# A change to a kernel

A Trainium2 kernel in Tile. Each change is traced through the code before it is run; then its result is given, and at the end why.

## The inputs

From the reference program:

~~~python
D_MODEL = 1024
BATCH = 1
SEQ = 1024
DEPTH = 2
N_MIXERS = 2
N_ATTN_LAYERS = (DEPTH + 1) // 2
N_REC_LAYERS = DEPTH // 2
HEAD_DIM = 64
N_HEADS = D_MODEL // HEAD_DIM
N_KV_HEADS = 2
GROUP = N_HEADS // N_KV_HEADS
ATTN_WIDTH = N_HEADS * HEAD_DIM
KV_WIDTH = N_KV_HEADS * HEAD_DIM
ATTN_IN = 2 * ATTN_WIDTH + 2 * KV_WIDTH
WINDOW = 128
ATTN_BLOCK = 128
ROPE_THETA = 500000.0
ROPE_DIM = HEAD_DIM // 4
REC_HEADS = 8
REC_KEY_DIM = 128
REC_VALUE_DIM = D_MODEL // REC_HEADS
FORGET_DIM = REC_HEADS * REC_KEY_DIM
REC_WIDTH = REC_HEADS * REC_VALUE_DIM
REC_IN = 2 * FORGET_DIM + 2 * REC_WIDTH
REC_CHUNK = 32
NORM_EPS = 1e-6
kernel_name = "hybrid_swa_sink_hgrn2_interleaved"
_drawn_inputs = setup_inputs
def setup_inputs(seed: int = 0) -> dict:
    key = jax.random.key(seed)
    ks = jax.random.split(key, 16)
    f32 = jnp.float32
    x = jax.random.normal(ks[0], (BATCH, SEQ, D_MODEL), f32)
    offsets = jax.random.randint(ks[1], (BATCH, 1), 0, 4096, dtype=jnp.int32)
    positions = offsets + jnp.arange(SEQ, dtype=jnp.int32)[None, :]
    pre_norm_w = 1.0 + 0.02 * jax.random.normal(ks[2], (DEPTH, D_MODEL), f32)
    post_norm_w = 1.0 + 0.02 * jax.random.normal(ks[3], (DEPTH, D_MODEL), f32)
    attn_w_in = jax.random.normal(ks[4], (N_ATTN_LAYERS, D_MODEL, ATTN_IN), f32) * D_MODEL ** -0.5
    attn_b_in = 0.02 * jax.random.normal(ks[5], (N_ATTN_LAYERS, ATTN_IN), f32)
    attn_sinks = 0.5 * jax.random.normal(ks[6], (N_ATTN_LAYERS, N_HEADS), f32)
    attn_w_out = jax.random.normal(ks[7], (N_ATTN_LAYERS, ATTN_WIDTH, D_MODEL), f32) * ATTN_WIDTH ** -0.5
    attn_b_out = 0.02 * jax.random.normal(ks[8], (N_ATTN_LAYERS, D_MODEL), f32)
    rec_w_in = jax.random.normal(ks[9], (N_REC_LAYERS, D_MODEL, REC_IN), f32) * D_MODEL ** -0.5
    rec_lb_logits = 0.5 * jax.random.normal(ks[10], (DEPTH, FORGET_DIM), f32)
    rec_gnorm_w = 1.0 + 0.02 * jax.random.normal(ks[11], (N_REC_LAYERS, REC_VALUE_DIM), f32)
    rec_w_out = jax.random.normal(ks[12], (N_REC_LAYERS, REC_WIDTH, D_MODEL), f32) * REC_WIDTH ** -0.5
    return {"x": x, "positions": positions, "pre_norm_w": pre_norm_w, "post_norm_w": post_norm_w,
            "attn_w_in": attn_w_in, "attn_b_in": attn_b_in, "attn_sinks": attn_sinks,
            "attn_w_out": attn_w_out, "attn_b_out": attn_b_out, "rec_w_in": rec_w_in,
            "rec_lb_logits": rec_lb_logits, "rec_gnorm_w": rec_gnorm_w, "rec_w_out": rec_w_out}
def setup_inputs(seed=0):
    import zlib
    import numpy as np
    out = dict(_drawn_inputs(seed))
    spreads = {}
    factors = {'post_norm_w': 2.861, 'attn_sinks': 5.794, 'rec_gnorm_w': 4.678}
    for name, (base, spread) in spreads.items():
        noise = np.random.default_rng([zlib.crc32(name.encode()), seed]).standard_normal(out[name].shape)
        drawn = base * np.exp(spread * noise) if base else spread * noise
        out[name] = __import__('jax').numpy.asarray(drawn.astype(out[name].dtype))
    for name, factor in factors.items():
        out[name] = (out[name] * factor).astype(out[name].dtype)
    return out
~~~

## The kernel

This version passes the check below. Parts that the changes do not touch are left out, as marked.

~~~python
import numpy as np
import concourse.bass as bass
from concourse import mybir
F32 = mybir.dt.float32
F32R = mybir.dt.float32r
BF16 = mybir.dt.bfloat16
I32 = mybir.dt.int32
U8 = mybir.dt.uint8
AF = mybir.ActivationFunctionType
ALU = mybir.AluOpType
AX = mybir.AxisListType
PSUM = bass.MemoryType.PSUM
DRAM = bass.MemoryType.DRAM
P = 128
T = 1024
D = 1024
# ... lines 17 to 55 left out
def emit(tc, I, out):
# ... lines 57 to 65 left out
    with top:
# ... lines 67 to 69 left out
        dp = top.enter_context(tc.tile_pool(name="dram", bufs=1, space=DRAM))
# ... lines 71 to 74 left out
        tz, td, sd = [[dp.tile([4 * P, 512], F32, name=f"{n}{i}") for i in range(4)] for n in ("tz", "td", "sd")]
# ... lines 76 to 85 left out
        def hp():
            return tc.high_priority(offset=HP)
# ... lines 88 to 91 left out
        QZ, QO = (100, 108, 104, 112), (120, 128, 116, 124)
        SRC, INTO, E = [I["w"][i] for i in range(100)], {}, {}
        def entries(name, src, into=None):
            E[name] = len(SRC)
            for k in range(4):
                if into is not None:
                    INTO[len(SRC)] = (k, *into)
                SRC.append(I["w"][src + k] if isinstance(src, int) else src[k * P:(k + 1) * P, :])
        for e in (("z1", QZ[0]), ("zS3", sd[0], (1, 1)), ("z7", tz[0]), ("zS2", sd[1], (0, 2)), ("z6", tz[1]), ("z4", tz[2]),
                  ("zS1", sd[2], (1, 3)), ("z5", tz[3]), ("zS4", sd[3], (0, 4)), ("z3", QZ[3]), ("z2", QZ[2]),
                  ("o1", QO[0]), ("o7", td[0]), ("o6", td[1]), ("o4", td[2]), ("o5", td[3]), ("o3", QO[3]), ("o2", QO[2])):
# ... lines 103 to 105 left out
        W = {"phase": 0, "pos": 0, "bank": 0, "plan": [], "split": 0, "fetch": 0, "left": {}, "place": {}, "dmas": {}, "split_ins": {}, "free": list(zip(whi, wlo))}
# ... lines 107 to 126 left out
        def advance(end=NS):
            while W["split"] < end:
# ... lines 129 to 142 left out
                with ExitStack() if W["plan"] else hp():
# ... lines 144 to 169 left out
        def mm(shape=(P, 512), tag="mm"):
            if W["plan"]:
# ... lines 172 to 174 left out
        def product(ps, k, stat, mov, first=0, last=NK - 1):
            (sh, sl), (mh, ml) = stat, mov
            for i, (a, b) in enumerate(((sh, mh), (sh, ml), (sl, mh))):
                W["mm"] = pe.matmul(ps, a, b, start=(k == first and i == 0), stop=(k == last and i == 2),
                                    skip_group_check=first is None)
            W["pos"] += 1
            while W["plan"] and W["plan"][0][0] <= W["pos"]:
                W["plan"].pop(0)[1]()
        def later(d, f, block=99):
            W["plan"].append((W["pos"] + d, f, block))
            W["plan"].sort(key=lambda e: e[0])
# ... lines 186 to 193 left out
        def proj_nat(first, t, c0=0, c1=512, tag="mm"):
            ps = mm((P, c1 - c0), tag)
            c = slice((t % 4) * P, (t % 4 + 1) * P)
# ... lines 197 to 209 left out
        def row_rstd(pool, xt, junk=None):
            if junk is None:
# ... lines 212 to 215 left out
        def norm_rows(pool, xt, hn, r=None):
            v.tensor_scalar(hn, xt, row_rstd(pool, xt) if r is None else r, None, op0=ALU.mult)
# ... lines 218 to 233 left out
        def xt_load(dst, k, half):
            sy.dma_start(dst[:, k, :], I["xt"][k * P:(k + 1) * P, half * 512:(half + 1) * 512])
# ... lines 236 to 246 left out
        def rope_tables(sp, cosT, sinT, cosK, tK):
# ... lines 248 to 252 left out
            def neg_frac(x):
                t = t1 if x is t0 else t1[:, 0, :]
# ... lines 255 to 279 left out
            def tables(half):
                cs = slice(half * 512, (half + 1) * 512)
# ... lines 282 to 284 left out
            def key_rows(half):
                cs = slice(half * 512, (half + 1) * 512)
                nc.gpsimd.tensor_scalar(cosK[:, cs], cosT[:, cs], cst[:, C_MK:C_MK + 1], cst[:, C_MK + 1:C_MK + 2],
                                        op0=ALU.mult, op1=ALU.add)
            def for_keys():
                m32 = sp.tile([P, M_L], I32, name="m32")
                nc.sync.dma_start(m32, I["msk"][:, :M_L])
# ... lines 292 to 299 left out
        def layer0():
# ... lines 301 to 314 left out
            def scaled(ps, half, t=None):
                if half:
                    return ps
                if t is None:
# ... lines 319 to 323 left out
            def q_unit(g, ct, half, ps=None, at=None, sc=None):
                if ps is None:
                    ps = proj_feat(q_first(g, ct), half)
                with hp():
                    b = bias(2 + 4 * g + ct)
                    cs = slice(half * 512, (half + 1) * 512)
                    if sc is None:
                        sc = scaled(ps, half)
                    ps = sc
                    if at is None:
# ... lines 334 to 337 left out
                    hs = slice(8 * g, 8 * g + 8)
                    own = lambda x: ql if ql is not None else x.bitcast(F32R)
                    if ct == 0:
                        qf = qp.tile([P, 512], F32, tag="th", bufs=3, name="qf") if half else ps
                        tB = qp.tile([P, 512], F32, tag="th", bufs=3, name="qtB")
                        nc.scalar.activation(qf, ps, AF.Identity, bias=b)
                        for o, i in ((0, 64), (64, 0)):
                            v.tensor_tensor(tB[o:o + 64], qf[i:i + 64], sinT[o:o + 64, cs], op=ALU.mult)
                        v.tensor_tensor(qf, qf, cosT[:, cs], op=ALU.mult)
                        v.tensor_tensor(qf, qf, tB, op=ALU.add)
                        nc.scalar.activation(qh, qf, AF.Copy)
                        ql = own(qf)
                        v.tensor_tensor(ql, qf, qh.bitcast(F32), op=ALU.subtract)
# ... lines 351 to 359 left out
            with pool("start", "right") as sp:
# ... lines 361 to 370 left out
                def x_load(j, half):
                    t = half * 4 + j
                    sy.dma_start(rows[half][j], I["x"][t * P:(t + 1) * P, :])
# ... lines 374 to 391 left out
                with tc.high_priority(offset=1000):
# ... lines 393 to 458 left out
                def k_unit(half):
                    cs = slice(half * 512, (half + 1) * 512)
# ... lines 461 to 466 left out
                    for o in range(4):
                        s1, s2 = slice(32 * o, 32 * o + 8), slice(32 * (o ^ 1), 32 * (o ^ 1) + 8)
                        s3 = slice(64 * (o % 2), 64 * (o % 2) + 8)
# ... lines 470 to 483 left out
                def v_unit(half, ps=None, sc=None):
                    if ps is None:
                        ps = proj_feat(0, half)
                    with hp():
                        ps = scaled(ps, half) if sc is None else sc
# ... lines 489 to 529 left out
            with pool("att", "right") as ap:
# ... lines 531 to 558 left out
                def scores(g, b, par):
# ... lines 560 to 571 left out
                    for hp in range(2):
# ... lines 573 to 577 left out
                        dst = sm[:, hp * 2:hp * 2 + 2, :P]
                        if b > 0:
                            nc.scalar.activation(dst, ps[:, :, 64:64 + P], AF.Copy)
                        src = ps[:, :, :nkk].rearrange("p i (u c) -> p i u c", c=64)[:, :, ::-3 if b else -1, :]
                        mk = msk[:, :P] if b else msk[:, P:]
                        v.copy_predicated(dst.rearrange("p i (u c) -> p i u c", c=64),
# ... lines 584 to 596 left out
                def turned(g, b, par):
# ... lines 598 to 606 left out
                    for l, src in enumerate((pTh, pTl)):
                        if b > 0:
                            r = slice(64 - 64 * l, 128 - 64 * l)
                            nc.gpsimd.affine_select(mY[r, :, :64], src[64:, :, :64].bitcast(F32), [[0, 4], [-1, 64]],
                                                    ALU.is_gt, 0.0, base=0, channel_multiplier=1)
                        r = slice(64 * l, 64 * l + 64)
# ... lines 613 to 649 left out
                def at_once(f, *a):
                    with tc.high_priority(offset=2000):
# ... lines 652 to 659 left out
                def g_split(half, p0=0, p1=8):
                    assert half or not any(e[2] < 8 + 4 for e in W["plan"])
# ... lines 662 to 674 left out
                while W["plan"]:
                    W["plan"].pop(0)[1]()
# ... lines 677 to 681 left out
        def out0_consts(ka):
            bout = [ka.tile([P, 512], F32, tag="qh", bufs=2, name=f"bout{i}") for i in range(2)]
            for i in range(2):
                nc.sync.dma_start(bout[i], I["bc"][0:1, i * 512:(i + 1) * 512].to_broadcast([P, 512]))
# ... lines 686 to 697 left out
        def output0(o, fp, vo1):
            a21 = {}
            def sums(k, half, pt, scale):
                a1, a2 = vo1[:, k % 4, :], vo1[:, 4 + k % 4, :]
                r = slice(k % 4 * P, k % 4 * P + P)
# ... lines 703 to 717 left out
            nc.sync.dma_start(wpost, I["bc"][1:2, :].to_broadcast([P, D]))
# ... lines 719 to 722 left out
            def row(t):
# ... lines 724 to 727 left out
                nc.sync.dma_start(xr, I["x"][t * P:(t + 1) * P, :])
                xn = xns[t] = fp.tile([P, D], F32, tag="xn", bufs=2, name="xn")
                for i, yh in enumerate((o["y"][t], y)):
                    cs = slice(i * 512, (i + 1) * 512)
# ... lines 732 to 749 left out
        def mixer1(fast, vo, rp, p1z):
            def i_unit(c, t):
                ps = proj_nat(52 if c == 0 else 76, t)
                nc.scalar.activation(vo[c][:, t, :], ps, AF.Copy)
            m32 = rp.tile([P, M_N - M_L], I32, tag="S", name="m32")
            nc.sync.dma_start(m32, I["msk"][:, M_L:])
            msk = rp.tile([P, M_N - M_L], U8, name="msk")
# ... lines 757 to 759 left out
            def qf_unit(h, isf, half):
                ps = proj_feat(60 + 4 * h + 2 * isf + 8 * (h // 4), half)
                cs = slice(half * 512, (half + 1) * 512)
                if (h, isf) not in qfk:
                    if isf and fast:
                        qfk[h, 1] = Fs[h % 2]
                    else:
                        qfk[h, isf] = rp.tile([P, T], F32, tag="qf"[isf], bufs=2 if isf else nb3, name="qf")
                dst = qfk[h, isf][:, cs]
                if not isf:
                    sg = rp.tile([P, 512], F32, tag="sg", bufs=2, name="sg")
                    nc.scalar.activation(sg, ps, AF.Sigmoid)
                    v.tensor_tensor(dst, ps, sg, op=ALU.mult)
                else:
                    if (h, 2) not in qfk:
                        qfk[h, 2] = rp.tile([P, T], F32, tag="k", bufs=nb3, name="kk")
                    kk = qfk[h, 2][:, cs]
                    lb, ol = lbt[:, 1, h:h + 1], lbt[:, 0, h:h + 1]
                    nc.scalar.activation(dst, ps, AF.Sigmoid)
                    nc.scalar.activation(kk, ps, AF.Sigmoid, scale=-1.0)
                    nc.gpsimd.tensor_scalar(dst, dst, ol, lb, op0=ALU.mult, op1=ALU.add)
                    nc.gpsimd.tensor_scalar(kk, kk, ol, 1.0, op0=ALU.mult, op1=ALU.mult)
            def scores_tree(X, F, Y):
                sc = rp.tile([P, 8, P], F32, tag="sc", bufs=2, name="sc")
                for b4 in range(2):
                    ps = pp.tile([P, 4, P], F32, tag="s", name="pss")
                    for i in range(4):
                        cs = slice((b4 * 4 + i) * P, (b4 * 4 + i + 1) * P)
# ... lines 788 to 792 left out
                for l in range(7):
# ... lines 794 to 798 left out
                    for c in range(8):
                        bs = slice(c * (64 // n), (c + 1) * (64 // n))
                        nc.tensor.matmul(ps[:, c, :], Y[:, c * P:(c + 1) * P], Xv[:, bs, 1, :], start=True, stop=True)
                    dst = sc.rearrange("p c (b two n) -> p c b two n", two=2, n=n)[:, :, :, 1, :]
                    mk = msk[:, 64 * l:64 * (l + 1)].rearrange("p (b n) -> p b n", n=n)
                    v.copy_predicated(dst, mk.unsqueeze(1).to_broadcast([P, 8, 64 // n, n]),
# ... lines 805 to 809 left out
                    nt = rp.tile([P, nb], F32, tag=f"tot{l}", name="tot")
# ... lines 811 to 813 left out
            if fast:
                scs = [rp.tile([P, 8, P], F32, name=f"sc{i}") for i in range(2)]
                F1 = rp.tile([P, T], F32, name="F1")
                E1 = rp.tile([P, T], F32, name="E1")
                Fs = [rp.tile([P, T + 16], F32, name=f"gate{i}") for i in range(2)]
                def zeros():
# ... lines 820 to 822 left out
            def scores_block(h, Q, F, K):
# ... lines 824 to 826 left out
                U = rp.tile([P, T], F32, tag="U", name="U")
                V = rp.tile([P, T], F32, tag="V", name="V")
# ... lines 829 to 834 left out
                tt = rp.tile([P, 6, 32], F32, tag="tt", bufs=2, name="tt")
# ... lines 836 to 846 left out
                nc.gpsimd.tensor_copy(M2[:, :, 1, :], Q2[:, :, 1, :])
                nc.gpsimd.tensor_copy(N2[:, :, 0, :], K2[:, :, 0, :])
                v.tensor_tensor(N2[:, :, 1, :], K2[:, :, 1, :], r2, op=ALU.mult)
                v.tensor_tensor(Q2[:, :, 1, :], Q2[:, :, 1, :], e1, op=ALU.mult)
                nc.gpsimd.tensor_tensor(K2[:, :, 0, :], K2[:, :, 0, :], e2, op=ALU.mult)
                X, Y = Q, K
                ps = pp.tile([P, 8, 32], F32, tag="s", name="psd")
                for c in range(8):
                    for o in range(0, P, 32):
                        cs = slice(c * P + o, c * P + o + 32)
                        nc.tensor.matmul(ps[o:o + 32, c, :], V[:, cs], U[:, cs], start=True, stop=True)
                for o in range(0, P, 32):
                    r = slice(o, o + 32)
                    mk = msk[r, M_D - M_L + o:M_D - M_L + o + 32]
                    v.copy_predicated(sc[r, :, r], mk.unsqueeze(1).to_broadcast([32, 8, 32]), ps[r])
                ps = pp.tile([P, 4, 32], F32, tag="s", name="pss")
                for c in range(8):
                    for j in range(2):
                        o, q = c * P + 64 * j, 64 * j + 32 * (c % 2)
                        nc.tensor.matmul(ps[q:q + 32, c // 2, :], Y[:, o:o + 32], X[:, o + 32:o + 64], start=True, stop=True)
                for o in (0, 64):
                    for q in range(2):
                        nc.scalar.activation(sc[o:o + 32, q::2, o + 32:o + 64], ps[o + 32 * q:o + 32 * q + 32], AF.Copy)
                for n, tot in ((32, t32), (64, t64)):
                    Xv, Yv = blk(X, n), blk(Y, n)
                    nb = T // (2 * n)
                    tv = tot.rearrange("p (b two) -> p b two", two=2)
                    v.tensor_tensor(Xv[:, :, 1, :], Xv[:, :, 1, :], tv[:, :, 0:1].to_broadcast([P, nb, n]), op=ALU.mult)
                    nc.gpsimd.tensor_tensor(Yv[:, :, 0, :], Yv[:, :, 0, :], tv[:, :, 1:2].to_broadcast([P, nb, n]),
                                            op=ALU.mult)
                    if n == 32:
                        ps = pp.tile([P, 4, 64], F32, tag="s", name="psq")
                        for c in range(8):
                            for o in (0, 32):
                                q = 64 * (c % 2) + o
                                nc.tensor.matmul(ps[q:q + 32, c // 2, :], Y[:, c * P + o:c * P + o + 32],
                                                 X[:, c * P + 64:(c + 1) * P], start=True, stop=True)
                        for q in range(2):
                            nc.scalar.activation(sc[:64, q::2, 64:], ps[64 * q:64 * q + 64], AF.Copy)
                return sc, X, Y, t128
            def rec(h):
                vt = vo[h // 4]
                hc = slice((h % 4) * P, (h % 4 + 1) * P)
                ins = (qfk[h, 0], qfk[h, 1], qfk[h, 2])
                sc, X, Y, tot = scores_block(h, *ins) if fast else scores_tree(*ins)
                yn = rp.tile([P, 8, P], F32, tag="yn", name="yn")
                S = rp.tile([P, 8, P], F32, tag="S", name="S")
                for b4 in range(2):
                    pt = pp.tile([P, 4, P], F32, tag="t", name="pst")
                    for i in range(4):
                        c = b4 * 4 + i
                        nc.tensor.transpose(pt[:, i, :], Y[:, c * P:(c + 1) * P], ident)
                    nc.scalar.activation(yn[:, b4 * 4:b4 * 4 + 4, :], pt, AF.Copy)
                    pk = pp.tile([P, 4, P], F32, tag="o", name="psk")
                    for i in range(4):
                        c = b4 * 4 + i
                        if c < 7:
                            nc.tensor.matmul(pk[:, i, :], yn[:, c, :], vt[:, c, hc], start=True, stop=True)
                    for i in range(4):
                        c = b4 * 4 + i
                        if c == 0:
                            v.tensor_copy(S[:, 1, :], pk[:, 0, :])
                        elif c < 7:
                            v.scalar_tensor_tensor(S[:, c + 1, :], S[:, c, :], tot[:, c:c + 1], pk[:, i, :],
                                                   op0=ALU.mult, op1=ALU.add)
                ss = rp.tile([P, 8], F32, tag="oss", bufs=2, name="oss")
                for b4 in range(2):
                    po = pp.tile([P, 4, P], F32, tag="o", name="pso")
                    for i in range(4):
                        c = b4 * 4 + i
                        nc.tensor.matmul(po[:, i, :], sc[:, c, :], vt[:, c, hc], start=True, stop=(c == 0))
                        if c > 0:
                            nc.tensor.matmul(po[:, i, :], X[:, c * P:(c + 1) * P], S[:, c, :], start=False, stop=True)
                    for i in range(4):
                        jk = rp.tile([P, P], F32, tag="jk", name="jk")
                        nc.scalar.activation(jk, po[:, i, :], AF.Square, scale=P ** -0.5,
                                             accum_out=ss[:, b4 * 4 + i:b4 * 4 + i + 1])
                    r = rstd_of(rp, ss[:, b4 * 4:b4 * 4 + 4], 4)
                    v.tensor_tensor(vt[:, b4 * 4:b4 * 4 + 4, hc], po, r.unsqueeze(2).to_broadcast([P, 4, P]), op=ALU.mult)
            QF = [(0, 0), (1, 0), (0, 1), (1, 1)]
# ... lines 927 to 957 stand in the diff
                return [F1, E1] + [a.rearrange("p a b -> p (a b)") for a in scs]
            return [rp.tile([P, D], F32, tag="sc", bufs=2, name="xr") for i in range(2)]
        def next_phase():
            W["phase"] += 1
            advance()
        def part(ps, left, e, t, more, cols=(0, 512)):
            c = slice(t * P, (t + 1) * P)
            for k in range(4):
                hi, lo = left[k]
                product(ps, k, (hi[:, c], lo[:, c]), weight(E[e], k, *cols), None if more else 0, 3)
                used(E[e] + k)
        def quad(k0, half):
            return [act[k0 + k, half] for k in range(4)]
        def first_part(t, dst):
            ps = mm()
            part(ps, quad(0, 0), "z1", t, False)
            nc.scalar.activation(dst, ps, AF.Copy)
        def final1(vo, fp, p1z, spare):
            def pair(tag, bufs=1):
                x = fp.tile([P, 2, 512], F32, tag=tag, bufs=bufs, name="pair")
                return [x[:, i, :] for i in range(2)]
            (z3, u30), (u31, u32), (u33, p10), (p11, p12) = (pair(t, 3) for t in ("q", "k", "q", "k"))
            p13 = spare.pop()[:, :512]
            wpost = fp.tile([P, D], F32, tag="q", bufs=3, name="wpost1")
            xrb = [fp.tile([P, D], F32, tag="k", bufs=3, name="xr")] + spare
            p1z.append(z3)
            u3, p1 = [u30, u31, u32, u33], [p10, p11, p12, p13]
            sgs = [fp.tile([P, 512], F32, tag="sg", bufs=2, name="sg") for i in range(2)]
            ssall = fp.tile([P, 2, 9], F32, name="ssall")
            af = {(k, 1): x for ks, t in (((0, 1), "U"), ((2, 3), "V"), ((4, 5), "yn"), ((6, 7), "S")) for k, x in zip(ks, pair(t))}
            af.update({(k, 0): vo[k // 4][:, 4 + k % 4, :] for k in range(NK)})
            a11, a21, a12, a22 = ([af[k0 + k, half] for k in range(4)] for k0, half in ((4, 0), (4, 1), (0, 0), (0, 1)))
            def split(pair, x):
                nc.scalar.activation(pair[0], x, AF.Copy)
                v.tensor_tensor(pair[1], x, pair[0].bitcast(F32), op=ALU.subtract)
            def turned(half, ks):
                for k in ks:
                    pt = pp.tile([P, 512], F32, tag="to"[k % 2], name="pst")
                    for j in range(4):
                        nc.tensor.transpose(pt[:, j * P:(j + 1) * P],
                                            vo[k // 4][:, half * 4 + j, (k % 4) * P:(k % 4 + 1) * P], ident)
                    nc.scalar.activation(af[k, half], pt, AF.Copy, scale=cst[:, C_GN:C_GN + 1])
            def row_part(c, t, y, x, ss):
                jk = sgs[t % 2]
                nc.scalar.activation(jk, y, AF.Square, scale=D ** -0.5, accum_out=ss)
                v.tensor_tensor(x, y, wpost[:, c * 512:(c + 1) * 512], op=ALU.mult)
            def add_eps(ss, eps):
                nc.gpsimd.tensor_scalar(ss, ss, eps, 1.0, op0=ALU.add, op1=ALU.mult)
            xrs = {}
            def x_rows(t):
                xrs[t] = xrb[t % len(xrb)]
                nc.sync.dma_start(xrs[t], x1d[t * P:(t + 1) * P, :])
            def finish(t, ss, eps, y0, y1):
                r = rstd_of(fp, ss, 1, eps)
                xr = xrs[t]
                for i, yh in enumerate((y0, y1)):
                    cs = slice(i * 512, (i + 1) * 512)
                    v.scalar_tensor_tensor(xr[:, cs], yh, r, xr[:, cs], op0=ALU.mult, op1=ALU.add)
# ... lines 1016 to 1022 stand in the diff
            for t in range(4):
                ps = mm()
                part(ps, quad(0, 1), "z7", t, False)
                nc.scalar.activation(u3[t], ps, AF.Copy)
            next_phase()
            for t in range(4):
                ps = mm()
                part(ps, quad(0, 0), "z6", t, False)
                v.tensor_tensor(p1[t], ps, p1z[t], op=ALU.add)
                v.tensor_tensor(u3[t], u3[t], p1[t], op=ALU.add)
            next_phase()
            for t in range(4):
                ps = mm(tag="to"[t % 2])
                part(ps, quad(4, 1), "z4", t, False)
                sg = sgs[t % 2]
                v.tensor_tensor(sg, ps, u3[t], op=ALU.add)
                gate(0, 4 + t, sg)
            p53 = []
            for t in range(4):
                p53.append(mm(tag=banks[t]))
                part(p53[t], quad(0, 1), "z5", t, False)
                v.tensor_tensor(u3[t], p53[t], u3[t], op=ALU.add)
                gate(1, 4 + t, u3[t])
                if t > 1:
                    turned(1, (2 * t - 4, 2 * t - 3))
            for t in range(4):
                part(p53[t], quad(0, 0), "z3", t, True)
                v.tensor_tensor(p1[t], p53[t], p1[t], op=ALU.add)
                gate(1, t, p1[t])
                if t > 1:
                    turned(1, (2 * t, 2 * t + 1))
            for t in range(4):
                ps = mm(tag="to"[t % 2])
                part(ps, quad(4, 0), "z2", t, False)
                v.tensor_tensor(p1z[t], ps, p1z[t], op=ALU.add)
                gate(0, t, p1z[t])
                if t in (1, 2):
                    turned(0, (2 * t + 2, 2 * t + 3))
                    for k in (2 * t - 2, 2 * t - 1):
                        split(act[4 + k, 1], a11[k])
                        v.tensor_tensor(a11[k], a11[k], a21[k], op=ALU.subtract)
                        split(act[k, 1], a11[k])
            nc.sync.dma_start(wpost, I["bc"][2:3, :].to_broadcast([P, D]))
            p12 = []
            for t in range(4):
                p12.append(mm(tag=banks[t]))
                part(p12[t], quad(4, 1), "o1", t, False)
                nc.scalar.activation(p1[t], p12[t], AF.Copy)
                v.tensor_tensor(a11[t], a22[t], a11[t], op=ALU.subtract)
                split(act[t, 0], a11[t])
                if t in (1, 2):
                    turned(0, (2 * t - 2, 2 * t - 1))
            for t in range(4):
                ps = mm(tag="to"[t % 2])
                part(ps, quad(0, 1), "o7", t, False)
                nc.scalar.activation(u3[t], ps, AF.Copy)
                split(act[4 + t, 0], a22[t])
                v.tensor_tensor(a21[t], a21[t], a22[t], op=ALU.add)
                split(act[4 + t, 1], a21[t])
            for t in range(4):
                ps = mm(tag="to"[t % 2])
                part(ps, quad(0, 0), "o6", t, False)
                v.tensor_tensor(p1[t], ps, p1[t], op=ALU.add)
                v.tensor_tensor(u3[t], u3[t], p1[t], op=ALU.add)
                v.tensor_tensor(a11[t], a12[t], a11[t], op=ALU.subtract)
                split(act[t, 1], a11[t])
            for t in range(4):
                ps = mm(tag="to"[t % 2])
                part(ps, quad(4, 0), "o4", t, False)
                x_rows(4 + t)
                v.tensor_tensor(a22[t], ps, u3[t], op=ALU.add)
                ss = ssall[:, 0, 4 + t:5 + t]
                row_part(0, 4 + t, a22[t], a22[t], ss)
                add_eps(ss, EPS)
                split(act[t, 0], a12[t])
            p53 = []
            for t in range(4):
                p53.append(mm(tag="to"[t % 2]))
                part(p53[t], quad(4, 1), "o5", t, False)
                v.tensor_tensor(u3[t], p53[t], u3[t], op=ALU.add)
# ... lines 1103 to 1117 left out
        def network(fast):
            keep, oc = layer0()
            with pool("vo", "left") as vp:
                vo = [o0.rearrange("p a (b c) -> p (a b) c", b=2), vp.tile([P, 8, 512], F32, name="vo1")]
                with pool("fin0", "right") as fp:
                    output0(oc, fp, vo[1])
                keep.close()
                with pool("p1z", "right") as zp:
                    p1z = [zp.tile([P, 512], F32, name=f"p1z{t}") for t in range(3)]
                    with pool("rec", "left") as rp:
                        final1(vo, rp, p1z, mixer1(fast, vo, rp, p1z))
        nc.scalar.dma_start(cst[:, C_INV:], I["cst"])
        nc.scalar.dma_start(pos, I["pos"].unsqueeze(0).to_broadcast([8, 16, 64]))
        o0v = o0.rearrange("p a (b c) -> p (a b) c", b=2)
        xt_load(o0v, 0, 0)
        for f in FIRST[:2]:
            nc.sync.dma_start(wraw[f], I["w"][f])
        for k in range(1, 4):
            xt_load(o0v, k, 0)
        for f in FIRST[2:]:
            nc.sync.dma_start(wraw[f], I["w"][f])
# ... lines 1139 to 1153 left out
        def arm(fast):
            W.update(phase=0, split=0, fetch=NR, left={}, place={}, free=list(zip(whi, wlo)))
            network(fast)
# ... lines 1157 to 1160 left out
def host_arrays(x, positions, pre_norm_w, post_norm_w, attn_w_in, attn_b_in, attn_sinks, attn_w_out, attn_b_out,
# ... lines 1162 to 1171 left out
    def qf(h0):
        return slots_feat(np.concatenate([wr[:, s + h * P:s + (h + 1) * P] for h in range(h0, h0 + 4) for s in (0, 1024)],
                                         axis=1))
    w = np.concatenate([slots_feat(wa[:, c0:c1]) for c0, c1 in ((128, 256), (384, 768), (256, 384), (0, 128), (768, 1280),
                                                        (1792, 2304), (1280, 1792))]
                       + [slots(np.asarray(attn_w_out)[0]), slots(wr[:, 2048:2560]), qf(0), slots(wr[:, 2560:3072]),
                          qf(4), slots(wr[:, 3072:]), slots(np.asarray(rec_w_out)[0])], axis=0)
    cst = np.zeros((P, C_N), f)
# ... lines 1180 to 1187 left out
    msk = np.zeros((P, M_N), np.int32)
# ... lines 1189 to 1205 left out
def kernel(**inputs):
# ... lines 1207 to 1211 left out
    I = {k: nc.dram_tensor(f"in_{k}", a.shape, mybir.dt.from_np(a.dtype), kind="ExternalInput").ap()
         for k, a in arrays.items()}
    out = nc.dram_tensor("out_0_dram", (T, D), F32, kind="ExternalOutput").ap()
    with tile.TileContext(nc, schedule_with_timeline_sim=True) as tc:
        emit(tc, I, out)
    r = run_bass_kernel_spmd(nc, [{f"in_{k}": a for k, a in arrays.items()}], core_ids=[0])
    return r.results[0]["out_0_dram"].reshape(1, T, D)
~~~

## The check

Each version is built for the chip and then run in the instruction-level simulator with its race detector on. The run must end, and the outputs must be finite and agree with the reference within bounds. A version can fail by a data race, a semaphore race, a deadlock, NaN or inf, wrong values, a read of memory that it has not written, or a refusal by the build. The simulator fills memory that was never written with NaN and refuses most reads of bytes that still belong to an earlier tile. Tile gives a tile its slot at its first write; tiles of one tag take their slots in the order in which the code first writes them, while other ready work may be reordered; a deadlock over slots is found when the kernel is built.

## Change 1, to the kernel above

~~~diff
--- before.py
+++ after.py
@@ -927,31 +927,36 @@
             qf = lambda h: [lambda u=u: qf_unit(h, *u) for u in QF]
             iu = lambda c: [lambda t=t: i_unit(c, t) for t in range(8)]
             def weight_sums(k, quarters, dst, neg):
-                b = [rp.tile([P, 2, 512], F32, tag=t, name="bq") for t in ("yn", "S")]
-                b11, b21, b12, b22 = (x[:, i, :] for x in b for i in range(2))
-                for q, x in zip(quarters, (b11, b12, b21, b22)):
-                    nc.sync.dma_start(x, I["w"][q + k])
+                b11, b12, b22 = p1z
+                for q, x in zip(quarters, (b11, b12, None, b22)):
+                    if x is not None:
+                        nc.sync.dma_start(x, I["w"][q + k])
                 if neg:
                     v.tensor_tensor(b22, b12, b22, op=ALU.subtract)
                 else:
                     v.tensor_tensor(b22, b22, b12, op=ALU.subtract)
                 v.tensor_tensor(b12, b12, b11, op=ALU.subtract)
                 v.tensor_tensor(b11, b11, b22, op=ALU.subtract if neg else ALU.add)
+                r = slice(k * P, (k + 1) * P)
+                for d, x in ((3, b12), (0, b22), (1, b11)):
+                    nc.sync.dma_start(dst[d][r], x)
+                b21 = b12
+                nc.sync.dma_start(b21, I["w"][quarters[2] + k])
                 v.tensor_tensor(b21, b21, b11, op=ALU.subtract)
-                for d, x in zip(dst, (b22, b11, b21, b12)):
-                    nc.sync.dma_start(d[k * P:(k + 1) * P, :], x)
+                nc.sync.dma_start(dst[2][r], b21)
             rc = lambda h: [lambda: rec(h)]
-            def with_sums(units, *a):
-                ws = [lambda k=k: weight_sums(k, *a) for k in range(4)]
-                return units[:1] + ws[:1] + units[1:3] + ws[1:2] + units[3:5] + ws[2:3] + units[5:7] + ws[3:] + units[7:]
+            wz, wo = ([lambda k=k, q=q, d=d, n=n: weight_sums(k, q, d, n) for k in range(4)] for q, d, n in ((QZ, tz, True), (QO, td, False)))
+            def ahead(h):
+                with tc.high_priority(offset=1200):
+                    rec(h)
             def first_parts():
                 next_phase()
                 for t in range(3):
                     first_part(t, p1z[t])
-            plan = iu(0)
-            wo = [lambda k=k: weight_sums(k, QO, td, False) for k in range(4)]
-            plan = plan[:1] + wo[:1] + plan[1:3] + wo[1:2] + plan[3:5] + wo[2:3] + plan[5:7] + wo[3:] + plan[7:] + qf(0) + ([zeros] if fast else []) + qf(1) + rc(0) + qf(2) + rc(1) + qf(3) + rc(2) + with_sums(iu(1), QZ, tz, True) + rc(3)
-            plan += qf(4) + qf(5) + rc(4) + qf(6) + rc(5) + qf(7) + rc(6) + [first_parts] + rc(7)
+            i1 = iu(1)
+            plan = iu(0) + qf(0) + ([zeros] if fast else []) + qf(1) + wz[:1] + rc(0) + qf(2) + wz[1:2] + rc(1) + qf(3) + wz[2:3]
+            plan += rc(2) + i1[:4] + wz[3:] + i1[4:] + wo[:1] + rc(3) + qf(4) + wo[1:2] + qf(5) + wo[2:3] + rc(4) + qf(6)
+            plan += wo[3:] + rc(5) + qf(7) + [lambda: ahead(6), first_parts, lambda: ahead(7)]
             for u in plan:
                 u()
             if fast:
@@ -1016,7 +1021,7 @@
                     nc.sync.dma_start(out[t * P:(t + 1) * P, cs], xr[:, cs])
             def gate(c, t, z):
                 nc.scalar.activation(z, z, AF.Silu)
-                nc.gpsimd.tensor_tensor(vo[c][:, t, :], vo[c][:, t, :], z, op=ALU.mult)
+                v.tensor_tensor(vo[c][:, t, :], vo[c][:, t, :], z, op=ALU.mult)
             banks = ["mm", "mm", "s", "s"]
             first_part(3, p1z[3])
             next_phase()
~~~

### Trace

1. The diff, in order.
- `weight_sums`: the two [P, 2, 512] tiles in tags "yn" and "S" go. `b11, b12, b22 = p1z` takes their place, and the fourth operand `b21` reuses the bytes of `b12` after its store. The DRAM stores to `dst[0..3]` are reordered.
- `with_sums` goes. `wz` and `wo` are lists of four closures each.
- `ahead(h)` traces `rec(h)` under `high_priority(offset=1200)`.
- The plan is rebuilt: `wz` is spread from before rc(0) to inside iu(1), and `wo` from before rc(3) to before rc(5).
- `gate`: the product moves from GpSimd to VectorE.

2. Does the unpacking fit? `network` builds `p1z` with `range(3)`, and `p1z.append(z3)` stands in `final1`. `mixer1(...)` is an argument of `final1`, so it is evaluated before that body runs. The list has three members at every call. Each is [P, 512] F32, the shape of a slot loaded before into `x[:, i, :]`.

3. Algebra for QZ = (100, 108, 104, 112), k = 0, neg True. Old loads: b11=w100, b12=w108, b21=w104, b22=w112. New zip: w100 to b11, w108 to b12, None skipped for 104, w112 to b22. Then b22 = w108-w112, b12 = w108-w100, b11 = w100-b22, the same lines as before. Stores: dst[3]=b12, dst[0]=b22, dst[1]=b11. The old order was zip(dst, (b22, b11, b21, b12)), so dst[0]=b22, dst[1]=b11, dst[2]=b21, dst[3]=b12. These match. Then `I["w"][quarters[2] + k]` is w104, `b21 - b11` gives w104-b11, stored to dst[2]. For QO, k = 3: w123, w131, w119, w127, with b22 = w127-w131 and b11 = w123+b22, then w119-b11. Again the old values.

4. Can the reload of `b12` overtake the store that reads it? Both are DMAs, and the Trainium skill's DMA page says that two DMAs on one queue are not ordered by the queue. `b21 = b12` is the same tile object, so the tracked access history holds a read (store to dst[3]) followed by a write (load of w104), and Tile puts a completion wait between them. The store is traced before the load. Likewise the next k's load of b11 follows the store of b11 and the subtract that reads it, and the next load of b12 follows the store to dst[2]. This write-after-read closes through the tile dependency.

5. Rows: `r = slice(k * P, (k + 1) * P)` runs over 0:128, 128:256, 256:384, 384:512 of [4P, 512] tiles. All 512 rows of each of four tiles are written, once k has run 0 to 3. `wz` slices are [:1], [1:2], [2:3], [3:]; `wo` slices are the same. Each closure binds k, q, d, n as defaults, so late binding does not mix QZ with QO. The flags are True for z and False for o, as before.

6. Are tz and td written before their fetch is traced? The fetch lines in `advance` are left out, but the entry order is printed. SRC index 100..103 is z1, 104..107 zS3, 108 the first of tz[0]. The old plan traced the last QZ sum after seven units of iu(1); the new one traces it after four, with the weights 76..83 in use in both. It is no later than before. For td: entries z1 to z2 are ten names, 40 rows, so o1 starts at 140 and o7, the first td reader, at 144. The last `wo` is traced after qf(6), whose units use weights below 100, so a fetch would have to run more than 44 entries ahead. The z entries also have to pass phase steps that start only in `first_parts`. The ring's size is not printed; on printed lines nothing reaches td that early.

7. Who holds the bytes of p1z? The pool `zp` opens after fin0 closes, and its tiles live through `final1`. Their first write moves from `first_part` to a DMA before rc(0). The region may have belonged to fin0 or earlier right-side tiles; Tile orders the first write behind their releases. Does anything else write p1z between sums and use? The last sum is wo[3], before rc(5); `first_parts` then writes p1z[0..2] through `nc.scalar.activation(dst, ps, AF.Copy)`. That write waits for the last store and subtract. No p1z value is needed across it.

8. Tags "yn" and "S": removing "bq" leaves `yn`, `S` in `rec` and the pairs in `final1`, all 4096 bytes per partition, so the slot size is unchanged and no pool grows. `m32` in tag "S" keeps its place before the first rec. It was followed by a bq tile and is now followed by rec's S; its release depends only on its own readers, which come from the mask copy.

9. Plan order against slots. Heads: qf(0), qf(1), rc(0), qf(2), rc(1), qf(3), rc(2), iu(1), rc(3), qf(4), qf(5), rc(4), qf(6), rc(5), qf(7), rec(6), first_parts, rec(7). This is the old order with sums interspersed. Gate tile Fs[1]: head 7 writes it after rec(5) is traced; Fs[0] for head 6 after rec(4). vo[1] is filled by i1[:4] and i1[4:], t = 0..7, before rc(4) reads it. Weight consumption stays 52.., 60.., 76.., 84...

10. Can `ahead` cause a slot cycle? rec(6) and rec(7) use PSUM tags "s", "t", "o" and, among others, rp tags U, V, tt, yn, S, oss, jk. `first_parts` uses PSUM tag "mm". Take rec(7)'s first write of "yn": it needs rec(6)'s yn read out by the matmuls into `pk`, all traced earlier and none dependent on rec(7). After it, final1's pair in "yn" is first written later in code. Priority reorders only ready work, while tags keep code order; with the holder's accesses all traced earlier, this slot wait points backwards. Inside rec no `product` is called, so no planned callback lands at the raised priority.

11. `gate` on VectorE: z is sg, u3[t], p1[t] or p1z[t], all SBUF F32 starting at partition 0; vo is SBUF from partition 0 as well. Two SBUF inputs in the same quadrant avoid the hang that the Trainium skill's VectorE page describes. The output is in place element for element, and a two-source fp32 op has no 2-port mode that would split it. The following transposes read vo through the tracked tile.

12. Weighing: no step leads to a wrong value, an unordered access or a cycle. The riskiest new access is the load of w104 into `b12` while its store to dst[3] may be in flight, closed by `b21 = b12` naming the same tracked tile. What remains is the scheduler's handling of the offset of 1200 and the unseen fetch depth. The forecast is a pass.

Verdict before the run: it passes the check (chance of passing: 86 in 100).

### Result

The version passed the check.

## Why change 1 passed

A near version produced NaN or inf:

~~~text
NonfiniteError: tz0_72 has 65536 nan elements, 100%
~~~

From that version to this one:

~~~diff
--- before.py
+++ after.py
@@ -946,5 +946,5 @@
                 nc.sync.dma_start(dst[2][r], b21)
             rc = lambda h: [lambda: rec(h)]
-            wz, wo = ([lambda k=k: weight_sums(k, q, d, n) for k in range(4)] for q, d, n in ((QZ, tz, True), (QO, td, False)))
+            wz, wo = ([lambda k=k, q=q, d=d, n=n: weight_sums(k, q, d, n) for k in range(4)] for q, d, n in ((QZ, tz, True), (QO, td, False)))
             def ahead(h):
                 with tc.high_priority(offset=1200):
~~~

The easiest place to break was the construction of `wz` and `wo`. One generator builds both lists, and each lambda runs only later, from the plan. This version binds `k=k, q=q, d=d, n=n` as defaults, so the closures in `wz` keep `QZ, tz, True` and those in `wo` keep `QO, td, False`.

The near version bound only `k=k`. By Python's closure rule, `q`, `d` and `n` were then read at call time, after the unpacking had exhausted the generator, when they stood at `QO, td, False`. All eight calls stored into `td`, and none wrote `tz`. The message fits: `tz0_72 has 65536 nan elements, 100%`. That is 128 x 512, one block of `tz[0]`, the source of entry `z7`, still holding the NaN fill of unwritten memory.

The other risk is the shared buffer. `b21 = b12` keeps one tracked tile, so the reload waits for the store to `dst[3]`. The Trainium skill's DMA page says a queue alone gives no such order; the wait comes from Tile's tracking.

On a chip. No chip run of this version is shown, and a pass in the simulator leaves that open.

The trace in hindsight. The forecast was right. Step 5 decided it: "Each closure binds k, q, d, n as defaults, so late binding does not mix QZ with QO", which is the fault of the near version. Step 6 is false in "z1 to z2 are ten names, 40 rows, so o1 starts at 140 and o7, the first td reader, at 144": the code lists eleven names, 44 rows, so `o1` starts at 144 and `o7` at 148. The margin is larger, and its conclusion stands. Step 6 rested on the left-out fetch lines, and step 10 partly on left-out lines of `scores_block`. The pass settles in the simulator the doubts over fetch depth and the offset of 1200.

To carry over. When a change builds several lists of deferred lambdas in one comprehension or generator, check that every loop variable the body uses is bound as a default, not just the innermost index, and that each destination buffer is then written by some call.
